# A change to a kernel

A Trainium2 kernel in raw Bass. Each change is traced through the code before it is run; then its result is given, and at the end why.

## The inputs

From the reference program:

~~~python
D_MODEL = 1024
BATCH = 1
SEQ = 256
DEPTH = 4
GRID_W = 64
CTX_LEN = 256
N_MIXERS = 3
N_CONV_LAYERS = (DEPTH + 2) // 3
N_SSM_LAYERS = (DEPTH + 1) // 3
N_ATTN_LAYERS = DEPTH // 3
DEEPNORM_ALPHA = (2 * DEPTH) ** 0.25
DEEPNORM_BETA = (8 * DEPTH) ** -0.25
LN_EPS = 1e-5
RMS_EPS = 1e-6
CONV_WIDTH = 31
SSM_D_INNER = 2 * D_MODEL
SSM_HEAD_DIM = 64
SSM_HEADS = SSM_D_INNER // SSM_HEAD_DIM
SSM_GROUPS = 8
SSM_HPG = SSM_HEADS // SSM_GROUPS
SSM_STATE = 128
SSM_CONV_WIDTH = 5
SSM_CHUNK = 128
SSM_BC = SSM_GROUPS * SSM_STATE
SSM_XBC = SSM_D_INNER + 2 * SSM_BC
SSM_IN = SSM_D_INNER + SSM_XBC + 2 * SSM_HEADS
ATTN_HEAD_DIM = 64
ATTN_HEADS = D_MODEL // ATTN_HEAD_DIM
ATTN_KV_HEADS = 4
ATTN_Q_PER_KV = ATTN_HEADS // ATTN_KV_HEADS
ATTN_QKV = (ATTN_HEADS + 2 * ATTN_KV_HEADS) * ATTN_HEAD_DIM
ATTN_BLOCK = 128
ROPE_THETA = 10000.0
FFN_HIDDEN = -(-8 * D_MODEL // (3 * 256)) * 256
F32 = jnp.float32
kernel_name = "hybrid_conv_ssd_gqa_diffusion_trunk"
~~~

The reference program's inputs, by name, type and shape:

~~~text
x: float32 [1, 256, 1024]
c: float32 [1, 1024]
ctx: float32 [1, 256, 1024]
c_ctx: float32 [1024]
ada_w: float32 [4, 1024, 6144]
ada_b: float32 [4, 6144]
ln_mix_g: float32 [4, 1024]
ln_mix_b: float32 [4, 1024]
ln_ffn_g: float32 [4, 1024]
ln_ffn_b: float32 [4, 1024]
ffn_w1: float32 [4, 1024, 2816]
ffn_w3: float32 [4, 1024, 2816]
ffn_w2: float32 [4, 2816, 1024]
conv_pw1_w: float32 [2, 1024, 2048]
conv_pw1_b: float32 [2, 2048]
conv_dw_w: float32 [2, 31, 1024]
conv_dw_b: float32 [2, 1024]
conv_norm_g: float32 [2, 1024]
conv_norm_b: float32 [2, 1024]
conv_pw2_w: float32 [2, 1024, 1024]
conv_pw2_b: float32 [2, 1024]
ssm_in_w: float32 [1, 1024, 6208]
ssm_conv_w: float32 [1, 5, 4096]
ssm_conv_b: float32 [1, 4096]
ssm_a_log: float32 [1, 64]
ssm_dt_bias: float32 [1, 64]
ssm_d: float32 [1, 32]
ssm_norm_g: float32 [1, 2048]
ssm_out_w: float32 [1, 2048, 1024]
attn_qkv_w: float32 [1, 1024, 1536]
attn_q_norm: float32 [1, 64]
attn_k_norm: float32 [1, 64]
attn_out_w: float32 [1, 1024, 1024]
~~~

## The kernel

This version passes the check below. Parts that the changes do not touch are left out, as marked.

~~~python
from contextlib import ExitStack
import numpy as np
import concourse.bass as bass
from concourse import mybir
F32 = mybir.dt.float32
F32R = mybir.dt.float32r
ALU = mybir.AluOpType
ACT = mybir.ActivationFunctionType
P = 128
D = 1024
KT = D // P
SEG = 256
N = 2 * SEG
DEPTH = 4
MIX, FFN = 0, 1
# ... lines 16 to 19 left out
VW = SEG + 2 * PAD
FH = -(-8 * D // (3 * 256)) * 256
HT = FH // P
# ... lines 23 to 26 left out
HD = 64
CW = 5
XW = SEG + CW - 1
CH = 128
NC = N // CH
PE_TAPS = {0: 6, 3: 11}
CONV_LAYERS, SSM_LAYER, ATTN_LAYER = (0, 3), 1, 2
UNIT = 8 * P
CHUNKS = 6 * D // N
# ... lines 36 to 43 left out
NORMS = [("conv", 0), (MIX, 0), (FFN, 0), (MIX, 1), (FFN, 1), (MIX, 2), (FFN, 2), ("conv", 3), (MIX, 3), (FFN, 3)]
OPERANDS = [((MIX, 0), 8), (("conv", 0), 8), ((FFN, 0), 8), ((MIX, 1), 8), (("ssm", 1), 16), ((FFN, 1), 8), ((MIX, 2), 8),
            (("attn", 2), 8), ((FFN, 2), 8), ((MIX, 3), 8), (("conv", 3), 8), ((FFN, 3), 8)]
X_BASE = {key: sum(n for _, n in OPERANDS[:i]) for i, (key, _) in enumerate(OPERANDS)}
def params():
    at, out = 0, {}
    for name, width in (
# ... lines 51 to 53 left out
        + [("ada_b", DEPTH * 96), ("sconv", 32 * (CW + 1)), ("snorm", 16), ("sskip", 16), ("dt_b", 1), ("a_log", 1),
           ("qk_g", 10), ("eps_ln", 1), ("eps_rms", 1), ("one", 1)]
    ):
        out[name] = (at, width)
        at += width
    return out, at
PAR, NPAR = params()
CST = {"ident": 0, "mask_f": 128, "mask_b": 256, "sel": 384}
NCST = 386
ATT = {"rot": NCST, "headmean": NCST + 128, "cos": NCST + 256, "sin": NCST + 512}
NATT = 768
def program(nc, xT, condT, par_d, cst_d, adaw, wstream, out_d, layers=DEPTH):
    root = ExitStack()
    with root:
# ... lines 68 to 78 left out
        cst = sb("cst_sb", [P, NCST])
# ... lines 80 to 86 left out
        act_tmp = sb("act_tmp", [P, 2, N])
# ... lines 88 to 92 left out
        bank = [root.enter_context(nc.psum_tensor(f"bank{i}", [P, N], F32)) for i in range(8)]
# ... lines 94 to 99 left out
        with ExitStack() as s:
            sb("conv_offset", [P, HT * SEG + 2 * UNIT], F32, s)
# ... lines 102 to 128 left out
        with ExitStack() as s:
            att = sb("att", [P, NATT], F32, s)
            kv = sb("kv", [P, 4, N], F32, s)
            q = sb("q", [P, 8 * SEG], F32, s)
            vtok = sb("vtok", [P, NC, 4 * HD], F32, s)
            qcur = sb("qcur", [P, 2, SEG], F32, s)
# ... lines 135 to 216 left out
        att_landed = sem("att_landed")
        qkv_free = sem("qkv_free")
        qkv_done = sem("qkv_done")
        vt_done = sem("vt_done")
        vt_read = sem("vt_read")
        hsq_ready = sem("hsq_ready")
        hms_done = sem("hms_done")
        hrs_ready = sem("hrs_ready")
        hn_ready = sem("hn_ready")
        rot_done = sem("rot_done")
# ... lines 227 to 235 left out
        STATES = ((6, 0), (6, 1), (7, 0), (3, 0), (3, 1), (7, 1))
        def unit_done(n):
            return 2 + n + 1
        def segs(L):
            return (0, 1) if L < ATTN_LAYER else (1,)
        def first(L):
            return segs(L)[0] * SEG
        def tok(L):
            return slice(first(L), N)
        WIDE = ffn_base(ATTN_LAYER)
        def ring(n):
            return 2 if n < WIDE else 4
        def split_slot(n):
# ... lines 249 to 251 left out
            at = HT * SEG + (u - 2) * UNIT
            return hidh[:, at:at + UNIT], hidl[:, at:at + UNIT]
        def col(name, k, width=1):
            at = PAR[name][0]
            return par[:, at + k:at + k + width]
        def modc(L, m, k, c):
            at = (m * KT + k) * 2 + c
            return mod[:, L % 2, at:at + 1]
# ... lines 260 to 263 left out
        LEAD_IN = {(which, L): 0 if which == FFN and L + 1 == SSM_LAYER else 2 for which in (MIX, FFN) for L in range(DEPTH)}
# ... lines 265 to 267 left out
        def _(sp):
            sp.dma_start(condraw[:, :, :], condT).then_inc(cond_landed, 16)
            for c in range(EARLY):
                sp.dma_start(ada_early[:, c, :, :], adaw[c, :, :, :]).then_inc(early_landed[c], 16)
                if c == 0:
                    sp.dma_start(cst[:, :], cst_d[:, 0:NCST]).then_inc(par_landed, 16)
# ... lines 274 to 282 left out
            with sp.Fori(1, whole // 4) as i:
# ... lines 284 to 287 left out
            for k in range(KT):
                sp.wait_ge(h_ready, k + 1)
                if layers == DEPTH:
                    sp.dma_start(out_d[:, k, :], h[:, k, SEG:N]).then_inc(out_landed, 16)
# ... lines 292 to 295 left out
        def _(pool):
# ... lines 297 to 301 left out
            for a, b in ((0, min(WIDE, used)), (WIDE, used)):
                if b - a >= 8:
                    with pool.Fori(0, (b - a) // 4) as i:
# ... lines 305 to 310 left out
        def _(act):
# ... lines 312 to 318 left out
            def high_part(base, g=0, stride=4):
                hi, _ = split_slot(base)
                n = g * stride + base
                act.wait_ge(raw_landed[base % 4], g * (4 * stride) + 16 * (base // 4 + 1))
                back = 2 if base < WIDE + 2 else 4
                act.wait_ge(split_free, n + (3 - back))
                act.activation(hi, raw[:, base % 4, :], ACT.Copy).then_inc(hi_ready, 1)
            def high_parts(a, b):
                b = min(b, used)
                for a, b in ((a, min(b, WIDE)), (max(a, WIDE), b)):
                    if b - a >= 8:
                        with act.Fori(0, (b - a) // 4) as i:
                            for c in range(4):
                                high_part(a + c, i)
                        a += (b - a) // 4 * 4
                    for n in range(a, b):
                        high_part(n)
            def first_residual():
                for k in range(KT):
                    act.wait_ge(x_ready, k + 1)
                    for c in range(2):
                        t = slice(c * SEG, (c + 1) * SEG)
                        ins = act.activation(h[:, k, t], h[:, k, t], ACT.Identity, scale=ALPHA, bias=gbias[:, k, c:c + 1])
                    ins.then_inc(ah_ready, 1)
            def squares(kind, L, src, tiles):
                li = NORMS.index((kind, L))
                for m in tiles:
# ... lines 346 to 350 left out
                    act.activation(act_tmp[:, m % 2, tok(L)], src(m), ACT.Square).then_inc(sq_ready, 1)
            def inverse_deviation(kind, L):
                act.wait_ge(var_ready, NORMS.index((kind, L)) + 1)
                act.activation(rs[:, tok(L)], tmp[:, 1, tok(L)], ACT.Ln, bias=col("eps_ln", 0))
                act.drain()
                act.activation(rs[:, tok(L)], rs[:, tok(L)], ACT.Exp, scale=-0.5).then_inc(rstd_ready, 1)
            def post_norm(L, which, a, end):
                li = NORMS.index((which, L))
                src = lambda m: h[:, m, tok(L)]
# ... lines 360 to 364 left out
                high_parts(a, early)
                squares(which, L, src, range(4))
                high_parts(early, early + 1)
                squares(which, L, src, range(4, KT))
                inverse_deviation(which, L)
                final = which == FFN and L == layers - 1
# ... lines 371 to 374 left out
                if final:
                    for k in range(KT):
                        act.wait_ge(u_ready, KT * li + k + 1)
                        act.activation(src(k), src(k), ACT.Identity, scale=col(f"ln_ffn_g{L}", k),
                                       bias=col(f"ln_ffn_b{L}", k)).then_inc(h_ready, 1)
                    return
                x0 = X_BASE[(FFN, L) if which == MIX else (MIX, L + 1)]
                for k in range(KT):
                    act.wait_ge(u_ready, KT * li + k + 1)
                    for c in segs(L):
                        t = slice(c * SEG, (c + 1) * SEG)
                        ins = act.activation(act_tmp[:, k % 2, t], h[:, k, t], ACT.Identity,
# ... lines 387 to 391 left out
                    if k == 2:
                        high_parts(early + 1, end + ring(end))
                    if k in (5, 7) and LEAD_IN[which, L]:
                        high_part(end + ring(end) + (k == 7))
                next_residual(KT - 1)
            def conv_mixer(L):
                j = CONV_LAYERS.index(L)
                act.preload_act_table_set("sigmoid_and_others")
                def pair(g, skip=0):
                    for c in range(skip, 3):
                        high_part(mix_base(L) + ring(mix_base(L)) + c, g)
                    for p in range(2):
# ... lines 404 to 408 left out
                        act.activation(act_tmp[:, p, tok(L)], bank[2 * p + 1][:, tok(L)], ACT.Sigmoid,
                                       bias=par[:, bass.ds(g * 2 + (PAR[f"pw1_b{j}"][0] + KT + p), 1)]
                                       ).then_inc(cgate_done[L], 1)
                    high_part(mix_base(L) + ring(mix_base(L)) + 3, g)
                    for p in range(2):
                        act.wait_ge(cpair_free[L], g * 2 + p + 3)
                        for i in range(PE_TAPS[L]):
                            w = par[:, bass.ds(g * (2 * (TAPS + 1)) + (p * (TAPS + 1) + PAR[f"dw{j}"][0] + i), 1)]
# ... lines 417 to 423 left out
                pair(0, LEAD_IN[FFN, L - 1] if L else 0)
                with act.Fori(1, 4) as g:
# ... lines 426 to 432 left out
                for m in range(KT):
                    act.wait_ge(u_ready, KT * li + m + 1)
                    z = cz[:, m * n:(m + 1) * n]
                    act.activation(z, z, ACT.Silu, scale=col(f"cn_g{j}", m), bias=col(f"cn_b{j}", m)
                                   ).then_inc(silu_ready, 1)
                lead = mix_base(L) + 16 + ring(mix_base(L))
                if L == 0:
                    high_parts(lead, lead + 2)
# ... lines 441 to 444 left out
            def ffn(L):
                act.preload_act_table_set("silu_and_others")
                lead = ring(ffn_base(L))
                if L + 1 < layers:
                    c0 = CHUNKS * (L + 1)
                def group(g, skip=0):
                    for c in range(skip, 2):
                        high_part(ffn_base(L) + lead + c, g)
                    if L + 1 < layers:
                        load_ada(g + (c0 + 1), 0, g * 2 + (2 * c0 + 1))
                        load_ada(g + (c0 + 1), 1, g * 2 + (2 * c0 + 2))
                    high_part(ffn_base(L) + lead + 2, g)
                    for p in range(2):
                        if p == 0:
                            act.wait_ge(pair_done[L], g + 1)
                        else:
                            act.wait_ge(split_free, unit_done(ffn_base(L) + g * 4 + 3))
                        act.wait_ge(pair_free[L], g * 2 + p + 1)
                        act.activation(act_tmp[:, p, tok(L)], bank[2 * p][:, tok(L)], ACT.Silu
                                       ).then_inc(gate_done[L], 1)
                    high_part(ffn_base(L) + lead + 3, g)
                group(0, LEAD_IN[MIX, L])
                with act.Fori(1, FG) as g:
                    group(g)
                post_norm(L, FFN, ffn_base(L) + 4 * FG + lead, ffn_base(L) + FFN_UNITS)
            def ssm_project(q, role):
# ... lines 471 to 474 left out
                else:
                    r = role - 2
                    act.activation(xraw[:, r, :, 2:2 + SEG], half(bank[r % 2][:, :]), ACT.Copy).then_inc(proj_read, 1)
# ... lines 478 to 480 left out
            def ssm_group(it, gg):
                g = it * 2 + gg
                last = isinstance(it, int) and gg == 1
                base = mix_base(SSM_LAYER) + 7 + 6 * gg
                def decay(n):
# ... lines 486 to 489 left out
                    act.activation(act_tmp[:, n % 2, :], bank[(2, 4, 5)[n % 3]][:, :], ACT.Exp).then_inc(e_ready, 1)
                def unit(role):
# ... lines 492 to 495 left out
                    high_part(base + r, it, 12)
# ... lines 497 to 517 left out
            def ssm_mixer():
                b = mix_base(SSM_LAYER)
                t = lambda i: yall[0:64, i * N:(i + 1) * N]
                high_part(b + 2)
# ... lines 522 to 524 left out
                act.activation(t(3), t(2), ACT.Ln, bias=col("one", 0)[0:64, :]).then_inc(dt_log, 1)
                act.activation(t(9)[:, 0:1], col("a_log", 0)[0:64, :], ACT.Exp).then_inc(a_ready, 1)
                def project(q):
                    ssm_project(q, q + 1)
                    high_part(b + q + 2)
# ... lines 530 to 532 left out
                for c in range(NC):
                    cols = slice(c * CH, (c + 1) * CH)
                    for rows, end in ((slice(0, 32), (c + 1) * CH - 1), (slice(32, 64), c * CH)):
                        ins = act.activation(t(7)[rows, cols], cum[rows, cols], ACT.Exp, scale=-1.0,
# ... lines 537 to 546 left out
                act.activation(tokq[:, 3, :, :], bank[3][:, 256:512].rearrange("p (c h) -> p c h", c=NC), ACT.Exp
                               ).then_inc(tot_ready, 1)
                with act.Fori(0, GROUPS // 2 - 1) as it:
                    ssm_group(it, 0)
                    ssm_group(it, 1)
                ssm_group(GROUPS // 2 - 1, 0)
                ssm_group(GROUPS // 2 - 1, 1)
                act.preload_act_table_set("natural_log_exp_and_others")
                act.wait_ge(yg_ready, 2 * GROUPS)
                def squares_of(g):
                    if g >= 2:
                        act.wait_ge(gsq_used, g - 1)
                    for e in range(2):
                        act.activation(gsq[:, g % 2, e, :], yall[:, (2 * g + e) * N:(2 * g + e + 1) * N], ACT.Square
                                       ).then_inc(gsq_ready, 1)
                squares_of(0)
                for g in range(GROUPS):
                    if g + 1 < GROUPS:
                        squares_of(g + 1)
                    act.wait_ge(gsq_used, g + 1)
                    if g >= 2:
                        act.wait_ge(grs_used, g - 1)
                    act.activation(grs[:, g % 2, :], bank[4 + g % 2][:, :], ACT.Ln, scale=4.0, bias=col("eps_rms", 0))
                    act.drain()
                    act.activation(grs[:, g % 2, :], grs[:, g % 2, :], ACT.Exp, scale=-0.5).then_inc(grs_ready, 1)
                    if g:
                        high_part(b + 50 + g)
                post_norm(SSM_LAYER, MIX, b + 58, b + 65)
            def attn_mixer():
# ... lines 576 to 608 stand in the diff
                                   bias=asm_[:, s % 4, 1:2], accum_out=asm_[:, s % 4, 2:3]).then_inc(ex_ready, 1)
                def steps(it, last):
                    for s in range(8):
                        if not (last and s == 7):
                            numerators(it * 8 + s + 1, s + 1)
                        act.wait_ge(ptr_done, it * 8 + s + 1)
                        act.activation(pT[:, s % 2, :], bank[4 + s % 2][:, :], ACT.Copy).then_inc(pt_ready, 1)
                numerators(0, 0)
                with act.Fori(0, 3) as it:
                    steps(it, False)
                steps(3, True)
                post_norm(ATTN_LAYER, MIX, b + 14, WIDE)
            act.wait_ge(cond_landed, 16)
            act.wait_ge(cleared, 1)
            act.activation(cond[:, :, 0:2], condraw[:, :, :], ACT.Silu).then_inc(cond_ready, 1)
            act.wait_ge(par_landed, 32)
            load_ada(EARLY, 0, 2 * EARLY)
            load_ada(EARLY, 1, None)
            high_parts(0, 2)
            for L in range(layers):
                if L in CONV_LAYERS:
                    conv_mixer(L)
                elif L == SSM_LAYER:
                    ssm_mixer()
                else:
                    attn_mixer()
                ffn(L)
        @block.tensor
        def _(pe):
            def four_tiles(n, like, xk, banks, cols, start, last=False, tile_done=(), before=None,
# ... lines 639 to 643 left out
                for t, kk in order:
# ... lines 645 to 648 left out
                    w = slice((kk * 4 + t) * P, (kk * 4 + t + 1) * P)
                    hi, lo = xk[kk]
                    for i, (a, b) in enumerate(((whi, hi), (wlo, hi), (whi, lo))):
                        mm = pe.matmul(banks[t][:, cols], a[:, w], b, start=start and kk == 0 and i == 0,
# ... lines 653 to 657 left out
            def x_tiles(cols, ku):
                return [(xh[:, 2 * ku + kk, cols], xl[:, 2 * ku + kk, cols]) for kk in range(2)]
# ... lines 660 to 688 left out
            def conv_shift(L, src):
                for m in range(4):
                    pe.wait_ge(z_ready, 4 * CONV_LAYERS.index(L) + m + 1)
                    mm = pe.matmul(bank[0][:, tok(L)], meanm[:, 1, :], src(m), start=m == 0, stop=m == 3)
                mm.then_inc(shift_done, 1)
            def conv_moments(L, src):
                li = NORMS.index(("conv", L))
                for m in range(KT):
                    pe.wait_ge(d_ready, KT * li + m + 1)
                    mm = pe.matmul(bank[1][:, tok(L)], meanm[:, 0, :], src(m), start=m == 0, stop=m == KT - 1)
# ... lines 699 to 701 left out
                    pe.matmul(bank[2][:, tok(L)], meanm[:, 0, :], act_tmp[:, m % 2, tok(L)], start=m == 0,
# ... lines 703 to 714 left out
            def ada_columns(c, b=5, at=0):
                pe.wait_ge(ada_row, c + 1)
                for q in range(4):
                    mm = pe.matmul(bank[b][:, bass.ds(at + 2 * q, 2)], adarow[:, q * P:(q + 1) * P],
                                   cst[:, CST["sel"]:CST["sel"] + 2], start=True, stop=True)
                mm.then_inc(ada_col, 1)
            def conv_mixer(L):
# ... lines 722 to 730 left out
                def taps(g):
                    for p in range(2):
                        pe.wait_ge(diag_ready[L], g * 2 + p + 1)
                        for i in range(PE_TAPS[L]):
                            mm = pe.matmul(half(bank[4 + p][:, :])[:, segs(L)[0]:2, :], diag[:, p, i, :],
                                           vbuf[:, p, segs(L)[0]:2, i:i + SEG], start=i == 0, stop=i == PE_TAPS[L] - 1)
# ... lines 737 to 747 left out
                with pe.Fori(0, 3) as g:
# ... lines 749 to 759 left out
            def ffn(L):
# ... lines 761 to 765 left out
                with pe.Fori(0, FG) as g:
                    for ku in range(4):
                        four_tiles(g * 4 + (ffn_base(L) + ku), ffn_base(L) + ku, x_tiles(tok(L), ku), bank[0:4], tok(L),
                                   ku == 0, ku == 3, [None, pair_done[L], None], before if ku == 0 else None,
                                   X_BASE[FFN, L] + 2 * ku)
# ... lines 771 to 776 left out
                def hid(k):
                    at = bass.ds(k * (N - first(L)), N - first(L))
                    return hidh[:, at], hidl[:, at]
                pe.wait_ge(pair_free[L], 2 + HT)
                for s in range(2):
# ... lines 782 to 789 left out
                    if s == 1:
                        shift(L, FFN)
                    with pe.Fori(0, (FG - 3) // 4) as i:
# ... lines 793 to 796 left out
                    if s == 1:
                        moments(L, FFN, False)
                    pe.wait_ge(hid_ready[L], HT)
                    unit(FG - 1, FG - 1, False, True)
                moments(L, FFN, True)
            def one_tile(q, slot, to, first=False):
                n = q + mix_base(SSM_LAYER)
                pe.wait_ge(split_ready, n + 1)
                for k in range(KT):
                    w = slice(k * P, (k + 1) * P)
                    if first:
                        pe.wait_ge(x_ready, X_BASE[MIX, SSM_LAYER] + k + 1)
                    for i, (a, b) in enumerate(((wh, xh), (wl, xh), (wh, xl))):
                        mm = pe.matmul(to[:, :], a[:, slot, w], b[:, k, :], start=k == 0 and i == 0,
                                       stop=k == KT - 1 and i == 2)
                mm.then_inc(split_free, 1)
            ORDER = ((0, 1, 2, 3), (1, 0, 3, 2))
            def ssm_group(it, gg):
                g = it * 2 + gg
                last = isinstance(it, int) and gg == 1
                B, C, x0 = xc[:, gg, 0, :], xc[:, gg, 1, :], xc[:, gg, 2:4, :]
                ch = lambda c: slice(c * CH, (c + 1) * CH)
# ... lines 819 to 832 left out
                def head(n):
# ... lines 834 to 839 left out
                    f = slice(r * HD, (r + 1) * HD)
                    for c in range(NC):
                        mm = pe.matmul(y[:, ch(c)], xdt[:, d, c, f], seg[:, n % 3, ch(c)], start=d == 0 and c == 0,
                                       stop=d == 1 and c == ORDER[1][0], skip_group_check=True)
                        at = ORDER[d].index(c)
                        if at:
                            mm = pe.matmul(y[:, ch(c)], hst[:, d, at - 1, f], act_tmp[:, n % 2, ch(c)], start=False,
# ... lines 847 to 852 left out
                for c in range(NC):
                    for t in range(2):
                        at = (c % 2) * 2 * P + t * P
                        mm = pe.transpose(bank[4 + c // 2][:, at:at + P], x0[:, t, ch(c)], ident)
# ... lines 857 to 862 left out
                for d in range(2):
# ... lines 864 to 866 left out
                    for i in range(3):
                        to, at = STATES[3 * d + i]
                        mm = pe.matmul(bank[to][:, at * 256:at * 256 + 256], btok[:, ORDER[d][i], :],
# ... lines 870 to 892 left out
            def ssm_mixer():
# ... lines 894 to 901 left out
                for q, src in enumerate((cum[0:64, :], t(0), t(7))):
                    for c in range(NC):
                        at = (q % 2) * 256 + c * 64
                        pe.transpose(bank[2 + q // 2][:, at:at + 64], src[:, c * CH:(c + 1) * CH], cst[0:64, 0:64])
# ... lines 906 to 908 left out
                with pe.Fori(0, GROUPS // 2 - 1) as it:
                    ssm_group(it, 0)
                    ssm_group(it, 1)
                ssm_group(GROUPS // 2 - 1, 0)
                ssm_group(GROUPS // 2 - 1, 1)
                n0 = mix_base(SSM_LAYER) + 49
                def x16(k):
                    a, b = (xh, xl) if k < KT else (x2h, x2l)
                    return a[:, k % KT, :], b[:, k % KT, :]
                def group_square(g):
                    pe.wait_ge(gsq_ready, 2 * g + 2)
                    if g >= 2:
                        pe.wait_ge(grs_ready, g - 1)
                    for e in range(2):
                        mm = pe.matmul(bank[4 + g % 2][:, :], meanm[:, 0, :], gsq[:, g % 2, e, :], start=e == 0, stop=e == 1)
                    mm.then_inc(gsq_used, 1)
                group_square(0)
                for s in range(2):
                    for ku in range(8):
                        if s == 0 and ku + 1 < GROUPS:
                            group_square(ku + 1)
                        if s == 1 and ku == 7:
                            moments(SSM_LAYER, MIX, False)
                        pe.wait_ge(x_ready, X_BASE["ssm", SSM_LAYER] + 2 * ku + 2)
                        n = n0 + 8 * s + ku
                        four_tiles(n, n, [x16(2 * ku), x16(2 * ku + 1)], bank[4 * s:4 * s + 4], tok(SSM_LAYER), ku == 0,
                                   ku == 7, [y_done] * 3)
                        if s == 1 and ku == 0:
                            shift(SSM_LAYER, MIX)
                moments(SSM_LAYER, MIX, True)
# ... lines 939 to 973 stand in the diff
                    rows = slice(64 * e, 64 * e + 64)
                    if s % 4 == 0:
                        pe.wait_ge(q_ready, it * 2 + a + 1)
                    pe.matmul(bank[s % 4][:, :], qcur[rows, a, qt * CH:(qt + 1) * CH], kv[rows, 2 + a, :],
                              start=True, stop=True).then_inc(sc_done, 1)
                def steps(it, last):
                    for s in range(9):
                        t = it * 8 + s
                        if s < 8 and not (last and s >= 5):
                            if s:
                                pe.wait_ge(ex_ready, t)
                            scores(it + (s + 3) // 8, (s + 3) % 8)
                        if s < 8:
                            pe.wait_ge(pr_ready, t + 1)
                            for c in range(NC):
                                mm = pe.transpose(bank[4 + s % 2][:, c * CH:(c + 1) * CH],
                                                  prob[:, s % 4, c * CH:(c + 1) * CH], cst[:, 0:P])
                            mm.then_inc(ptr_done, 1)
                        if s:
                            a, e, qt = (s - 1) // 4, (s - 1) // 2 % 2, (s - 1) % 2
                            v = slice((2 * a + e) * HD, (2 * a + e + 1) * HD)
                            if (s - 1) % 4 == 0:
                                pe.wait_ge(x_ready, it * 2 + (X_BASE["attn", L] + a - 1))
                            pe.wait_ge(pt_ready, t)
                            for c in range(NC):
                                mm = pe.matmul(bank[6 + a][64 * e:64 * e + 64, qt * CH:(qt + 1) * CH], vtok[:, c, v],
                                               pT[:, (s - 1) % 2, c * CH:(c + 1) * CH], start=c == 0, stop=c == NC - 1)
                            mm.then_inc(pv_done, 1)
                for s in range(3):
                    scores(0, s)
                with pe.Fori(0, 3) as it:
# ... lines 1005 to 1021 left out
        def _(dve):
# ... lines 1023 to 1025 left out
            def ada_to_mod(c, chunk, L):
                dve.wait_ge(ada_col, c + 1)
                dve.tensor_tensor(mod[:, L % 2, bass.ds(chunk * 8, 8)], bank[5][:, 0:8],
                                  par[:, bass.ds(chunk * 8 + (PAR["ada_b"][0] + 96 * L), 8)], ALU.add
                                  ).then_inc(mod_ready, 1)
            def finish_mod(L, scales=(1, 4)):
# ... lines 1032 to 1035 left out
                if L in CONV_LAYERS and 4 in scales:
                    gate = mod[:, L % 2, 32:48].rearrange("p (k c) -> p k c", c=2)
                    b = col(f"pw2_b{CONV_LAYERS.index(L)}", 0, KT)
# ... lines 1039 to 1041 left out
            def first_operand(k):
                for c in range(2):
                    t = slice(c * SEG, (c + 1) * SEG)
# ... lines 1045 to 1050 left out
            def fold_affine(L, which):
                nl, m = (L, 3) if which == MIX else (L + 1, 0)
                g, b = (col(f"ln_{lname(which)}_{x}{L}", 0, KT) for x in "gb")
# ... lines 1054 to 1062 left out
                if which == FFN and nl in CONV_LAYERS:
                    dve.tensor_tensor(affine[:, 40:48], affine[:, 40:48], gbias[:, :, 1], ALU.add)
            def deviations(kind, L, src):
# ... lines 1066 to 1077 left out
                for m in range(2):
                    centre(src(m), L)
# ... lines 1080 to 1082 left out
            def normalise(kind, L, m, src):
# ... lines 1084 to 1086 left out
                dve.tensor_tensor(src(m), src(m), rs[:, tok(L)], ALU.mult).then_inc(u_ready, 1)
            def post_norm(L, which, n_sweep):
                li = NORMS.index((which, L))
                src = lambda m: h[:, m, tok(L)]
                final = which == FFN and L == layers - 1
                dve.wait_ge(ah_ready, KT * (2 * L + which) + KT)
                def residual_sum(m, done=None):
# ... lines 1094 to 1098 left out
                    for c in segs(L):
                        u = slice(c * SEG, (c + 1) * SEG)
# ... lines 1101 to 1105 left out
                square = lambda m: act_tmp[:, m % 2, tok(L)]
# ... lines 1107 to 1115 left out
                dve.tensor_tensor(p(0), src(0), src(1), ALU.add)
                dve.tensor_tensor(p(1), src(2), src(3), ALU.add)
# ... lines 1118 to 1122 left out
                for m in range(4):
                    dve.tensor_tensor(src(m), src(m), bank[0][:, tok(L)], ALU.subtract).then_inc(d_ready, 1)
                dve.scalar_tensor_tensor(p(1), bank[0][:, tok(L)], -4.0, p(0), ALU.mult, ALU.add).then_inc(dsum_ready, 1)
                square_sum(0)
                for m in range(4, KT):
                    dve.tensor_tensor(src(m), src(m), bank[0][:, tok(L)], ALU.subtract)
# ... lines 1129 to 1133 left out
                dve.tensor_tensor(p(0), src(4), src(5), ALU.add).then_inc(dsum_ready, 1)
# ... lines 1135 to 1138 left out
                dve.tensor_tensor(p(1), src(6), src(7), ALU.add).then_inc(dsum_ready, 1)
                square_sum(3)
                deviations(which, L, src)
                if not final:
                    nxt = L + (which == FFN)
# ... lines 1144 to 1147 left out
                    elif nxt == ATTN_LAYER:
                        dve.memset(credit[:, 2:3], 0.0).then_inc(qkv_free, 4)
                def low(k):
                    dve.wait_ge(xf_ready, xf_before + k + 1)
                    dve.tensor_tensor(xl[:, k, tok(L)], act_tmp[:, k % 2, tok(L)], xh[:, k, tok(L)].bitcast(F32),
                                      ALU.subtract).then_inc(x_ready, 1)
                xf_before = KT * (2 * L + which)
                for k in range(KT):
                    normalise(which, L, k, src)
                    if not final:
                        dve.drain()
                        for c in segs(L):
                            t = slice(c * SEG, (c + 1) * SEG)
                            dve.tensor_scalar(xh[:, k, t], h[:, k, t], affine[:, 2 * k + c:2 * k + c + 1],
                                              affine[:, 16 + 2 * k + c:17 + 2 * k + c], ALU.mult, ALU.add)
                    if k + 2 < KT:
                        centre(src(k + 2), L)
# ... lines 1165 to 1167 left out
            def conv_mixer(L):
# ... lines 1169 to 1172 left out
                dve.memset(vbuf[:, :, :, PAD + SEG:VW], 0.0)
# ... lines 1174 to 1176 left out
                def pair(g, last, counted):
                    for p in range(2):
# ... lines 1179 to 1181 left out
                        dve.scalar_tensor_tensor(
                            vbuf[:, p, lo:2, PAD:PAD + SEG], half(bank[2 * p][:, :])[:, lo:2, :],
                            par[:, bass.ds(m + PAR[f"pw1_b{j}"][0], 1)], half(act_tmp[:, p, :])[:, lo:2, :],
                            ALU.add, ALU.mult).then_inc(cpair_free[L], 1)
                        dve.tensor_copy(dwc[:, p, :],
                                        par[:, bass.ds(m * (TAPS + 1) + PAR[f"dw{j}"][0], TAPS + 1)])
                    dve.drain()
                    for tap in range(PE_TAPS[L], TAPS):
                        for p in range(2):
                            acc = half(cacc[:, p, :])[:, lo:2, :]
                            v = vbuf[:, p, lo:2, tap:tap + SEG]
# ... lines 1193 to 1207 left out
                    for p in range(2):
                        m = g * 2 + p
                        dve.wait_ge(taps_done[L], m + 3)
                        ins = dve.tensor_tensor(cz[:, bass.ds(m * n, n)], cacc[:, p, tok(L)], bank[4 + p][:, tok(L)],
# ... lines 1212 to 1216 left out
                with dve.Fori(0, 2) as g:
# ... lines 1218 to 1221 left out
                if L == 0:
                    dve.wait_ge(ada_col, CHUNKS)
                    dve.tensor_tensor(mod[:, 0, 8 * EARLY:96], bank[7][:, 0:96 - 8 * EARLY],
                                      col("ada_b", 8 * EARLY, 96 - 8 * EARLY), ALU.add).then_inc(mod_ready, CHUNKS - EARLY)
# ... lines 1226 to 1239 left out
            def ffn(L):
                with dve.Fori(0, FG) as g:
                    if L + 1 < layers:
                        ada_to_sbuf(g + CHUNKS * (L + 1))
                    for p in range(2):
                        m = g * 2 + p
                        at = bass.ds(m * (N - first(L)), N - first(L))
                        s, y = act_tmp[:, p, tok(L)], bank[2 * p + 1][:, tok(L)]
                        dve.wait_ge(gate_done[L], m + 1)
                        dve.tensor_tensor(tmp[:, p, tok(L)], s, y, ALU.mult)
                        dve.tensor_tensor(hidh[:, at], s, y, ALU.mult).then_inc(pair_free[L], 1)
                        dve.drain()
                        dve.tensor_tensor(hidl[:, at], tmp[:, p, tok(L)], hidh[:, at].bitcast(F32), ALU.subtract
# ... lines 1253 to 1259 left out
            def ssm_conv(g, r):
                if r == 0:
                    at = PAR["sconv"][0]
                    for role, first_tile, step in ((0, 16, 1), (1, 24, 1), (2, 0, 2), (3, 1, 2)):
                        src = par[:, bass.ds(g * ((CW + 1) * step) + (at + (CW + 1) * first_tile), CW + 1)]
                        dve.tensor_copy(sconv[:, role, :], src)
                    dve.drain()
                if isinstance(g, int) and g == 0:
# ... lines 1268 to 1274 left out
                for tap in range(CW):
                    v, w = xraw[:, r, :, tap:tap + SEG], sconv[:, r, tap:tap + 1]
# ... lines 1277 to 1282 left out
            ORDER = ((0, 1, 2, 3), (1, 0, 3, 2))
            def ssm_group(it, gg):
                g = it * 2 + gg
                last = isinstance(it, int) and gg == 1
# ... lines 1287 to 1290 left out
                for d in range(2):
                    dve.tensor_copy(tg[:, :, d, :], tokq[:, :, :, :].rearrange("p q c h -> p (q c) h")
                                    [:, :, bass.ds(g * HPG + d * 32, HPG)])
                    ins = dve.tensor_copy(pick[0:64, d * HPG:(d + 1) * HPG, :],
                                          wide(cst[0:64, bass.ds(g * HPG + d * 32, HPG)], P))
# ... lines 1296 to 1306 left out
                def scaled_x(dst, q, d):
                    for b in range(2):
                        f = tg[:, q * NC + 2 * b:q * NC + 2 * b + 2, d, :]
                        ins = dve.tensor_tensor(heads4(dst[:, 2 * b:2 * b + 2, :]),
# ... lines 1311 to 1313 left out
                def states(d):
                    dve.wait_ge(st_done, g * 2 + d + 1)
                    for i in range(3):
                        to, at = STATES[3 * d + i]
                        new = bank[to][:, at * 256:at * 256 + 256]
# ... lines 1319 to 1337 left out
                def exponent(n):
# ... lines 1339 to 1342 left out
                    for c in range(NC):
                        cols = slice(c * CH, (c + 1) * CH)
                        ins = dve.tensor_scalar(seg[:, n % 3, cols], bank[(2, 4, 5)[n % 3]][:, cols],
                                                tg[:, c, d, r:r + 1], 0.0, ALU.subtract, ALU.min)
                    ins.then_inc(seg_ready, 1)
                def weigh(n):
# ... lines 1349 to 1352 left out
                    dve.tensor_tensor(act_tmp[:, n % 2, :], act_tmp[:, n % 2, :], xc[:, gg, 1, :], ALU.mult
# ... lines 1354 to 1364 left out
                for t in range(2):
                    y = yall[:, bass.ds(g * (2 * N) + t * N, N)]
                    dve.scalar_tensor_tensor(y, xc[:, gg, 2 + t, :], par[:, bass.ds(g * 2 + (PAR["sskip"][0] + t), 1)],
                                             bank[6 + t][:, :], ALU.mult, ALU.add)
                dve.drain()
                for t in range(2):
                    y = yall[:, bass.ds(g * (2 * N) + t * N, N)]
                    dve.tensor_tensor(y, y, zs[:, t, :], ALU.mult).then_inc(yg_ready, 1)
            def ssm_mixer():
# ... lines 1374 to 1377 left out
                dve.memset(xraw[:, :, :, 2 + SEG:XW], 0.0)
                dve.memset(ones, 1.0)
                dve.wait_ge(split_free, unit_done(mix_base(SSM_LAYER)))
                dve.tensor_scalar(x, bank[1][0:64, :], col("dt_b", 0)[0:64, :], None, ALU.add).then_inc(dt_read, 1)
# ... lines 1382 to 1405 left out
                for c in range(NC):
                    cols = slice(c * CH, (c + 1) * CH)
                    dve.tensor_tensor_scan(cum[0:32, cols], ones[0:32, 0:CH], nx[0:32, cols], 0.0, ALU.mult, ALU.add)
                    ins = dve.tensor_tensor_scan(cum[32:64, cols][:, ::-1], ones[32:64, 0:CH], nx[32:64, cols][:, ::-1],
# ... lines 1410 to 1412 left out
                for c in range(NC):
                    for rows, end in ((slice(0, 32), (c + 1) * CH - 1), (slice(32, 64), c * CH)):
# ... lines 1415 to 1429 left out
                with dve.Fori(0, GROUPS // 2 - 1) as it:
# ... lines 1431 to 1434 left out
                for g in range(GROUPS):
                    dve.wait_ge(grs_ready, g + 1)
                    f32 = (tmp, act_tmp)[g % 2]
                    for e in range(2):
                        k = 2 * g + e
                        a, b = (xh, xl) if k < KT else (x2h, x2l)
                        args = (yall[:, k * N:(k + 1) * N], col("snorm", k), grs[:, g % 2, :], ALU.mult, ALU.mult)
# ... lines 1442 to 1444 left out
                    for e in range(2):
                        k = 2 * g + e
                        a, b = (xh, xl) if k < KT else (x2h, x2l)
                        dve.tensor_tensor(b[:, k % KT, :], f32[:, e, :], a[:, k % KT, :].bitcast(F32), ALU.subtract
                                          ).then_inc(x_ready, 1)
                    dve.memset(credit[:, 2:3], 0.0).then_inc(grs_used, 1)
            def attn_mixer():
                dve.wait_ge(att_landed, 16)
                dve.wait_ge(vt_done, 1)
                for b in range(2):
                    ins = dve.tensor_copy(vtok[:, 2 * b:2 * b + 2, :], bank[6 + b][:, :].rearrange("p (c f) -> p c f", c=2))
                ins.then_inc(vt_read, 1)
                cos, sin = (att[:, ATT[n] - NCST:ATT[n] - NCST + SEG].unsqueeze(1) for n in ("cos", "sin"))
                def rotary(c0, gain, src, blocks):
                    t = slice(N - blocks * SEG, N)
                    wide = lambda a: a.rearrange("p (b t) -> p b t", b=blocks)
                    c, s_ = (a.broadcast_to([P, blocks, SEG]) for a in (cos, sin))
                    for e in range(2):
                        dve.wait_ge(hrs_ready, c0 + e + 1)
                        x = src(e, 0)
                        dve.scalar_tensor_tensor(x, x, gain, rsh[:, e, :], ALU.mult, ALU.mult).then_inc(hn_ready, 1)
                    dve.drain()
                    for e in range(2):
                        dve.wait_ge(rot_done, c0 + e + 1)
                        dve.tensor_tensor(wide(rtmp[:, e, 0, t]), wide(src(e, t.start)), c, ALU.mult)
                        dve.tensor_tensor(wide(rtmp[:, e, 1, t]), wide(bank[6 + e][:, t]), s_, ALU.mult)
                    dve.drain()
                    for e in range(2):
# ... lines 1473 to 1480 stand in the diff
                def maximum(t, s):
                    m = asm_[:, s % 4, :]
                    dve.wait_ge(sc_done, t + 1)
                    dve.tensor_reduce(m[:, 0:1], bank[s % 4][:, :], mybir.AxisListType.X, ALU.max)
                    dve.drain()
                    dve.tensor_scalar(m[:, 1:2], m[:, 0:1], -0.125, None, ALU.mult).then_inc(mx_ready, 1)
                def probabilities(t, s):
                    m = asm_[:, s % 4, :]
                    dve.wait_ge(ex_ready, t + 1)
                    dve.reciprocal(m[:, 3:4], m[:, 2:3])
                    dve.drain()
                    dve.tensor_scalar(prob[:, s % 4, :], prob[:, s % 4, :], m[:, 3:4], None, ALU.mult
                                      ).then_inc(pr_ready, 1)
                def output(it, a):
                    dve.wait_ge(pv_done, it * 8 + 4 * a + 4)
                    k = bass.ds(it + 4 * a, 1)
                    dve.tensor_copy(tmp[:, a, SEG:N], bank[6 + a][:, 0:SEG])
                    dve.tensor_copy(xh[:, k, SEG:N], bank[6 + a][:, 0:SEG].unsqueeze(1))
                    dve.drain()
                    dve.tensor_tensor(xl[:, k, SEG:N], tmp[:, a:a + 1, SEG:N], xh[:, k, SEG:N].bitcast(F32),
                                      ALU.subtract).then_inc(x_ready, 1)
                def steps(it, last):
                    for s in range(8):
                        if s in (3, 7) and not last:
                            next_q(it + 1, s // 4)
                        if not (last and s >= 6):
                            maximum(it * 8 + s + 2, s + 2)
                        if not (last and s == 7):
# ... lines 1509 to 1517 left out
                with dve.Fori(0, 3) as it:
# ... lines 1519 to 1525 left out
            with dve.Fori(0, EARLY) as c:
# ... lines 1527 to 1533 left out
            for L in range(layers):
# ... lines 1535 to 1546 left out
                post_norm(L, FFN, [n0 + FG - 1, n0 + 2 * FG - 1])
# ... lines 1548 to 1555 left out
def weight_units(i, layers=DEPTH):
    units = []
    def four(t, cols, ks):
        for k in ks:
            units.append([t[c][0][2 * k + kk, m] for kk in range(2) for c, m in enumerate(cols)])
# ... lines 1561 to 1569 left out
    for L in range(layers):
# ... lines 1571 to 1583 left out
        if L == ATTN_LAYER:
            w = np.asarray(i["attn_qkv_w"][0])
            kv = HD * 4
            w = np.concatenate([w[:, D + kv:], w[:, D:D + kv], w[:, :D][:, head_order()]], axis=1)
# ... lines 1588 to 1600 left out
def small_parameters(i):
    out = np.zeros((P, NPAR), np.float32)
    def put(name, a):
        at, width = PAR[name]
        a = np.asarray(a)
        out[:a.shape[0], at:at + width] = a
# ... lines 1607 to 1627 left out
    put("qk_g", np.concatenate([qk[0]] * 2 + [qk[1]] * 8, axis=1))
# ... lines 1629 to 1632 left out
def constants():
    c = np.zeros((P, NCST + NATT), np.float32)
# ... lines 1635 to 1638 left out
    rot = np.zeros((P, P), np.float32)
    rot[r[1::2], r[0::2]] = -1.0
    rot[r[0::2], r[1::2]] = 1.0
    c[:, ATT["rot"]:][:, :P] = rot
    c[:, ATT["headmean"]:][:, :P] = (r[None, :] // HD == r[:, None] // HD) / np.float32(HD)
    inv = np.float32(10000.0) ** (-np.arange(0, 32, 2, dtype=np.float32) / np.float32(32))
    t = np.arange(SEG)
    ang = np.concatenate([(t // 64).astype(np.float32)[:, None] * inv, (t % 64).astype(np.float32)[:, None] * inv], 1)
    c[:, ATT["cos"]:][:, :SEG] = np.cos(ang).T[(r % HD) // 2]
    c[:, ATT["sin"]:][:, :SEG] = np.sin(ang).T[(r % HD) // 2]
# ... lines 1649 to 1662 left out
def kernel(**inputs):
# ... lines 1664 to 1668 left out
    out = nc.dram_tensor("out", (P, KT, SEG), F32, kind="ExternalOutput").ap()
    program(nc, *args, out)
    got = run_bass_kernel_spmd(nc, [arrays], core_ids=[0]).results[0]["out"]
    return np.ascontiguousarray(got.transpose(2, 1, 0).reshape(1, SEG, D))
~~~

## The check

Each version is built for the chip and then run in the instruction-level simulator with its race detector on. The run must end, and the outputs must be finite and agree with the reference within bounds. A version can fail by a data race, a semaphore race, a deadlock, NaN or inf, wrong values, a read of memory that it has not written, or a refusal by the build. The simulator fills memory that was never written with NaN and refuses most reads of bytes that still belong to an earlier tile. The race detector takes semaphore waits and drains, with what follows from them, as order. Queue order serves between TensorE's matmuls and transposes, except in the row-tile case below; on another engine it does not order a compute instruction's write after an earlier compute instruction's read, whatever the distance. It also counts as data races, when nothing orders them, two engines on one PSUM bank and 32-partition quadrant, reads included; two matmuls from different row tiles of one tiling mode into one bank and quadrant; and two Pool instructions in which different Q7 cores both read or both write the same 16 partitions, the cores being counted from each operand's start partition. A wait on an engine's compute instruction covers its earlier compute instructions. Most reads of SBUF or PSUM bytes last written under another tensor's name are refused, padding included.

## Change 1, to the kernel above

~~~diff
--- before.py
+++ after.py
@@ -576,33 +576,42 @@
                 b = mix_base(ATTN_LAYER)
                 act.preload_act_table_set("natural_log_exp_and_others")
                 act.dma_start(att[:, :], cst_d[:, NCST:NCST + NATT]).then_inc(att_landed, 16)
-                def copy_out(g, i, to):
-                    for c in range(LEAD_IN[FFN, ATTN_LAYER - 1] if isinstance(g, int) else 0, 3):
-                        high_part(b + 2 + c, g)
+                def copy_out(g, to):
                     for t in range(4):
                         if t < 3:
                             act.wait_ge(qkv_done, g * 3 + t + 1)
                         else:
                             act.wait_ge(split_free, unit_done(b + g * 4 + 3))
-                        dst, src = to(i, t)
+                        dst, src = to(t)
                         act.activation(dst, src, ACT.Copy).then_inc(qkv_free, 1)
-                    high_part(b + 5, g)
-                copy_out(0, 0, lambda i, t: (kv[:, t, :], bank[t][:, :]))
-                with act.Fori(0, 2) as i:
-                    copy_out(i + 1, i, lambda i, t: (q[:, bass.ds(i * (4 * SEG) + t * SEG, SEG)], bank[t][:, SEG:N]))
-                def head_scales(c0, src):
+                def head_squares(src):
                     for e in range(2):
                         act.activation(act_tmp[:, e, :], src(e), ACT.Square).then_inc(hsq_ready, 1)
+                def head_scales(c0):
+                    if c0:
+                        act.wait_ge(hn_ready, c0)
                     for e in range(2):
                         act.wait_ge(hms_done, c0 + e + 1)
                         act.activation(rsh[:, e, :], bank[4 + e][:, :], ACT.Ln, bias=col("eps_rms", 0))
                     act.drain()
                     for e in range(2):
                         act.activation(rsh[:, e, :], rsh[:, e, :], ACT.Exp, scale=-0.5).then_inc(hrs_ready, 1)
-                    act.wait_ge(hn_ready, c0 + 2)
-                head_scales(0, lambda e: kv[:, 2 + e, :])
-                with act.Fori(0, 2) as i:
-                    head_scales(i * 2 + 2, lambda e: q[:, bass.ds(i * (4 * SEG) + e * N, N)])
+                high_parts(b + 2 + LEAD_IN[FFN, ATTN_LAYER - 1], b + 5)
+                copy_out(0, lambda t: (kv[:, t, :], bank[t][:, :]))
+                high_parts(b + 5, b + 7)
+                head_squares(lambda e: kv[:, 2 + e, :])
+                high_parts(b + 7, b + 8)
+                head_scales(0)
+                for g in (1, 2):
+                    high_parts(b + 4 + 4 * g, b + 5 + 4 * g)
+                    copy_out(g, lambda t: (q[:, (4 * g - 4 + t) * SEG:(4 * g - 3 + t) * SEG], bank[t][:, SEG:N]))
+                    high_parts(b + 5 + 4 * g, b + 6 + 4 * g)
+                    if g == 1:
+                        high_parts(b + 10, b + 11)
+                    head_squares(lambda e: q[:, (2 * g - 2 + e) * N:(2 * g - 1 + e) * N])
+                    if g == 1:
+                        high_parts(b + 11, b + 12)
+                    head_scales(2 * g)
                 def numerators(t, s):
                     act.wait_ge(mx_ready, t + 1)
                     act.activation(prob[:, s % 4, :], bank[s % 4][:, :], ACT.Exp, scale=0.125,
@@ -939,35 +948,41 @@
             def attn_mixer():
                 L = ATTN_LAYER
                 b = mix_base(L)
-                def group(g, cols):
+                def group(g, cols, kus=range(4)):
                     def before(t):
                         pe.wait_ge(qkv_free, g * 4 + t + 1)
-                    for ku in range(4):
+                    for ku in kus:
                         four_tiles(g * 4 + (b + ku), b + ku, x_tiles(cols, ku), bank[0:4], cols, ku == 0, ku == 3,
                                    [qkv_done] * 3, before if ku == 0 else None, X_BASE[MIX, L] + 2 * ku)
+                def head_means(c0):
+                    for e in range(2):
+                        pe.wait_ge(hsq_ready, c0 + e + 1)
+                        pe.matmul(bank[4 + e][:, :], att[:, ATT["headmean"] - NCST:ATT["headmean"] - NCST + P],
+                                  act_tmp[:, e, :], start=True, stop=True).then_inc(hms_done, 1)
+                def rotate(c0, src, cols):
+                    for e in range(2):
+                        pe.wait_ge(hn_ready, c0 + e + 1)
+                        pe.matmul(bank[6 + e][:, cols], att[:, ATT["rot"] - NCST:ATT["rot"] - NCST + P], src(e),
+                                  start=True, stop=True).then_inc(rot_done, 1)
                 group(0, slice(0, N))
-                with pe.Fori(0, 2) as i:
-                    group(i + 1, slice(SEG, N))
-                pe.wait_ge(qkv_free, 16)
+                group(1, slice(SEG, N), (0, 1))
+                pe.wait_ge(qkv_free, 8)
                 for c in range(NC):
                     for t in range(2):
                         at = (c % 2) * 2 * P + t * P
                         mm = pe.transpose(bank[6 + c // 2][:, at:at + P], kv[:, t, c * CH:(c + 1) * CH], cst[:, 0:P])
                 mm.then_inc(vt_done, 1)
+                pe.wait_ge(att_landed, 16)
+                head_means(0)
+                group(1, slice(SEG, N), (2, 3))
                 pe.wait_ge(vt_read, 1)
-                pe.wait_ge(att_landed, 16)
-                def head_products(c0, rotated, cols):
-                    for e in range(2):
-                        pe.wait_ge(hsq_ready, c0 + e + 1)
-                        pe.matmul(bank[4 + e][:, :], att[:, ATT["headmean"] - NCST:ATT["headmean"] - NCST + P], act_tmp[:, e, :],
-                                  start=True, stop=True).then_inc(hms_done, 1)
-                    for e in range(2):
-                        pe.wait_ge(hn_ready, c0 + e + 1)
-                        pe.matmul(bank[6 + e][:, cols], att[:, ATT["rot"] - NCST:ATT["rot"] - NCST + P], rotated(e),
-                                  start=True, stop=True).then_inc(rot_done, 1)
-                head_products(0, lambda e: kv[:, 2 + e, SEG:N], slice(SEG, N))
-                with pe.Fori(0, 2) as i:
-                    head_products(i * 2 + 2, lambda e: q[:, bass.ds(i * (4 * SEG) + e * N, N)], slice(0, N))
+                rotate(0, lambda e: kv[:, 2 + e, SEG:N], slice(SEG, N))
+                group(2, slice(SEG, N), (0, 1))
+                head_means(2)
+                group(2, slice(SEG, N), (2, 3))
+                rotate(2, lambda e: q[:, e * N:(e + 1) * N], slice(0, N))
+                head_means(4)
+                rotate(4, lambda e: q[:, (2 + e) * N:(3 + e) * N], slice(0, N))
                 pe.wait_ge(rope_done, 6)
                 def scores(it, s):
                     a, e, qt = s // 4, s // 2 % 2, s % 2
@@ -1473,8 +1488,8 @@
                         dve.tensor_tensor(src(e, t.start), rtmp[:, e, 0, t], rtmp[:, e, 1, t], ALU.add
                                           ).then_inc(rope_done, 1)
                 rotary(0, col("qk_g", 0), lambda e, at: kv[:, 2 + e, at:N], 1)
-                with dve.Fori(0, 2) as i:
-                    rotary(i * 2 + 2, col("qk_g", 2), lambda e, at: q[:, bass.ds(i * (4 * SEG) + (e * N + at), N - at)], 2)
+                for i in range(2):
+                    rotary(i * 2 + 2, col("qk_g", 2), lambda e, at: q[:, (2 * i + e) * N + at:(2 * i + e + 1) * N], 2)
                 dve.drain()
                 def next_q(it, a):
                     dve.tensor_copy(qcur[:, a, :], q[:, bass.ds(it * SEG + 4 * a * SEG, SEG)]).then_inc(q_ready, 1)
~~~

### Trace

1. Hunks in order.
 - ACT `attn_mixer`: the two `act.Fori` loops become straight code. `head_squares` and `head_scales` are split and interleaved with `copy_out` and `high_parts`. Touches kv, q, act_tmp, rsh, banks 0-5, hsq_ready, hms_done, hrs_ready, hn_ready, qkv_free.
 - PE `attn_mixer`: `group` takes `kus`; `head_means` and `rotate` are interleaved with half groups. `pe.wait_ge(qkv_free, 16)` becomes 8. Touches banks 0-7.
 - DVE: the rotary `Fori` becomes a Python loop with static q slices.

2. Is the order of high parts still complete? `LEAD_IN[FFN, 1]` is 2, so the first call makes b+4. Then come b+5, b+6, b+7; for g=1 b+8, b+9, b+10, b+11; for g=2 b+12, b+13. `post_norm` continues at b+14. Each unit appears once, in order, as before.

3. Can PE and ACT block each other? `high_part(n)` waits `split_free >= n + 1` here (`back` is 2), and `unit_done(n)` is n+3, so it waits for unit n-2.
 - b+6 waits for unit b+4, which needs `qkv_free` 5 to 8. The memset gave 4 and `copy_out(0)` gives 4, so it is met.
 - Squares 1 and 2 follow. PE has run b+4, b+5 and the transposes, then `head_means(0)`. b+7 needs b+5. Then `head_scales(0)` gets `hms_done` 1 and 2.
 - PE runs b+6, b+7, then `rotate(0)` on `hn_ready` 1 and 2, which DVE gives after `hrs_ready`. b+10 needs unit b+8, in `group(2, ..., (0, 1))`, which needs hi b+8 and `qkv_free` 12; both precede it in ACT order.
 - b+11 needs b+9. PE's b+10 and b+11 have their high parts before `head_scales(2)`. The last copies need unit b+11. No cycle appears.

4. Does bank 4+e get overwritten while ACT reads it? `head_means(2)` waits `hsq_ready` 3 and 4, raised by Squares queued after the Ln reads of `head_scales(0)`. A wait on a compute instruction covers that engine's earlier compute instructions. The same holds for `head_means(4)` with 5 and 6. Closed.

5. Is act_tmp rewritten while PE reads it? The Squares for g=1 come after `act.wait_ge(hms_done, 2)`, those for g=2 after `hms_done` 4. Closed by those waits.

6. Is rsh rewritten while DVE still reads it? `head_scales(2)` waits `hn_ready >= 2` and `head_scales(4)` waits 4. Each earlier pair of rsh reads is covered. The removed trailing wait for 6 guarded no later rsh write in the printed lines.

7. Banks 6 and 7: the transposes wait `qkv_free` 8, so kv rows 0 and 1 have been written. `rotate(0)` comes after `vt_read`. `rotate(2)` waits `hn_ready` 3 and 4, which DVE raises after its bank 6+e reads of `rotary(0)`. `rotate(4)` does the same with 5 and 6. Interleaving in the middle of a group does not disturb the accumulation: groups 1 and 2 accumulate in banks 0-3, while these products write 4-7. The Trainium skill confines a first matmul's clearing of written bits to its own bank and quadrants (PSUM page).

8. Indices: for g=1, `(4 * g - 4 + t) * SEG` covers q 0 to 1023, and the squares read 0-511 and 512-1023. For g=2 both cover 1024 to 2047. DVE's `(2 * i + e) * N` gives the same halves. Correct.

9. Do the Squares read kv and q only after ACT's own copies have landed? They are read-after-write pairs on one engine. The file puts `act.drain()` between the Ln and the Exp on rsh, and the check counts only waits and drains as order on ACT. The old code ran every head square after `copy_out(2)`. Its kv writes were covered by the qkv_done waits of later groups, whose PE work needed `qkv_free` 8. Its q reads came after an `hms_done` from PE, which had passed `qkv_free` 16.
 - g=0, new: `high_part(b + 6)` waits for unit b+4. That unit's `before(t)` waited `qkv_free` up to 8, the fourth kv copy. So the Square of kv is ordered.
 - g=1, new: `high_part(b + 10)` waits for unit b+8, whose `before` waited `g * 4 + t + 1` = 9 to 12, the four q copies. Ordered.

10. g=2, the last trip. ACT runs `high_parts(b + 12, b + 13)`, waiting for unit b+10, then `copy_out(2)`. Its fourth copy waits `unit_done(b + 11)` = b+14. The copies write q 1024 to 2047 and raise `qkv_free` to 16. Next is `high_parts(b + 13, b + 14)`, which waits `split_free >= b + 14`: the value already met before the fourth copy. Then `head_squares` reads q 1024-1535 and 1536-2047.

11. Could another wait between those copies and Squares carry the order? The extra high part exists only under `if g == 1`.
 - `raw_landed` for b+13 concerns a weight DMA; its counting lines in SP are left out, but nothing printed ties that DMA to `qkv_free`.
 - PE no longer waits for `qkv_free` 16. There is no group 3, so nobody printed waits for 13 to 16 before these Squares.
 - `head_scales(2)`'s wait on `hn_ready` 2 and `hms_done` 4 comes before the copies.
 - No `act.drain()` stands in `copy_out`, `high_part` or `head_squares`, all printed whole.
 One Copy for the high part lies between, and distance is not order. The Trainium skill says that a same-engine read-after-write is not made safe by the queue; its Vector page measured this on VectorE, and also for a ScalarE accumulator output used by the next operation. The pair Copy into q, Square out of q is therefore unordered.

12. Remaining: after `rope_done` 6 the score steps keep their waits. DVE's in-place q multiply waits `hrs_ready`, raised by ACT after the Squares, so it adds no further race.

13. Weighing: deadlock, slot order, PSUM banks and indices all close. The fault in steps 10 and 11 is fixed by the program text and holds on every schedule: the third group's Squares read q behind ACT's own Copies with neither a wait nor a drain. The forecast is a data race report on q.

Verdict before the run: it fails with a data race (chance of passing: 5 in 100).

### Result

The version failed with a data race.

~~~text
RaceCondition: Single-core race (core 0)
READ(q) without proper synchronization with prior op WRITE(q) which is Activation instruction #851, but this READ is only synchronized with Activation instructions through #847.
Prior Instruction I-1648 : ACT Activation wait:S[qkv_done]>=7 out=[dt.float32@q_set+1024:[[2048, 128], [1, 256]]] in=[dt.float32@bank0_set+256:[[512, 128], [1, 256]], 0, 1, 0] func=ActivationFunctionType.Copy  update:S[qkv_free]++1
Current Instruction I-1658 : ACT Activation out=[dt.float32@act_tmp_set:[[1024, 128], [1, 512]]] in=[dt.float32@q_set+1024:[[2048, 128], [1, 512]], 0, 1, 0] func=ActivationFunctionType.Square  update:S[hsq_ready]++1
~~~

## Trying a fix

Steps 10 and 11 found it. Instruction #851, I-1648, is `copy_out(2)`'s first Copy, into q at 1024 after `qkv_done` 7; I-1658 is the first Square, synchronized only through #847. The third trip must supply a drain or wait between them; only that trip lacks one.

~~~diff
--- before.py
+++ after.py
@@ -609,4 +609,6 @@
                     if g == 1:
                         high_parts(b + 10, b + 11)
+                    else:
+                        act.drain()
                     head_squares(lambda e: q[:, (2 * g - 2 + e) * N:(2 * g - 1 + e) * N])
                     if g == 1:
~~~

The drain stands after all four Copies of `copy_out(2)` and before both Squares, so every write of q 1024 to 2047 is ordered. It waits only for ACT's own instructions, whose inputs PE has already produced, and changes no count, so no deadlock arises. Trips 0 and 1 keep their waits through `split_free`. The remaining risk is a fault after I-1658 that this stop hid; the waits for banks, rsh and act_tmp appear closed. Chance of passing: 92 in 100.

The patched version passed the check.

The run confirms the cure: with `act.drain()` in the new `else` branch no race on q is reported, and no later fault appears. It was not run on a chip. The patch adds a little order beyond the need, since the drain also waits for the high part b+13. That Copy reads `raw`, which a weight DMA fills and PE does not produce; its own `raw_landed` wait stands before the drain already, so the drain adds no new dependence on another engine. It gives up the overlap of the Squares with ACT's unfinished work in the third trip; the interleaving stays. At the same place `act.wait_ge(qkv_free, 16)` would order the four Copies without waiting for b+13, since the count reaches 16 only with the last of them; that form was not run.

## Why change 1 failed

The rule that decides the case is that ACT's queue does not order a read after its own write; it comes from the message. Before the change, `pe.wait_ge(qkv_free, 16)` preceded the head products, and ACT waited `hms_done` before any q Square. The Vector page measured ScalarE only for an accumulator output used as `scale`; with a Copy intervening here, harm on a chip is unclear and not run.

The trace in hindsight. The forecast of the trace was right, and by the real cause. Steps 10 and 11 decided it. Step 9 correctly cleared groups 0 and 1; its account of the earlier kernel holds, since 4 + 3 × 4 = 16. Step 11 noted that the SP lines are left out; the message settles that nothing there orders the pair. The pass of the patched version supports the closures in steps 3 to 8 and 12 within the simulator, and shows no second fault behind the first.

To carry over. When work of one engine is reordered, or a wait through another engine is lowered or moved, check for every trip, the last included, which wait or drain still orders that engine's reads after its own writes; a unit wait that covers early trips may already be met in the last.
